# A change to a kernel

A Trainium2 kernel in raw Bass. Each change is traced through the code before it is run; then its result is given, and at the end why.

## The inputs

From the reference program:

~~~python
D_MODEL = 1024
BATCH = 1
SEQ = 256
DEPTH = 2
MEM_LEN = 256
HEAD_DIM = 64
SELF_WIDTH = 3 * D_MODEL // 4
N_MOBA_HEADS = SELF_WIDTH // HEAD_DIM
N_DIFF_HEADS = SELF_WIDTH // (2 * HEAD_DIM)
N_MEM_HEADS = 4
MEM_WIDTH = N_MEM_HEADS * HEAD_DIM
A_IN = 3 * SELF_WIDTH + MEM_WIDTH
B_IN = SELF_WIDTH + MEM_WIDTH
D_FF = 4 * D_MODEL
MOBA_BLOCK = 256
MOBA_TOPK = 3
Q_BLOCK = 128
MOBA_Q_CHUNK = 32
ROPE_THETA = 10000.0
EPS = 1e-6
NEG = -1e30
N_A_LAYERS = DEPTH // 2
N_B_LAYERS = DEPTH - N_A_LAYERS
DEPTH_2 = 1
CHUNK = 64
MIX_WIDTH = D_MODEL
A_WIDTH = MIX_WIDTH // 2
B_WIDTH = MIX_WIDTH - A_WIDTH
A_HEADS = A_WIDTH // HEAD_DIM
B_HEADS = B_WIDTH // HEAD_DIM
KV_LATENT = 128
IDX_HEADS = 4
IDX_DIM = 32
TOPK_MAX = 256
NUM_BUCKETS = 32
MAX_DISTANCE = 128
ROPE_BASE = 10000.0
RMS_EPS = 1e-6
GN_EPS = 1e-5
FFN_HIDDEN = ((-(-(8 * D_MODEL) // 3) + 255) // 256) * 256
IN_WIDTH = sum(IN_SIZES)
IN_OFFSETS = [int(o) for o in np.cumsum(IN_SIZES)[:-1]]
def setup_inputs(seed=0):
    out = dict(first_inputs(seed))
    for name, value in second_inputs(seed + 1).items():
        if name != "x":
            out[name + "_2"] = value
    return out
def setup_inputs(seed=0):
    import zlib
    import numpy as np
    out = dict(_drawn_inputs(seed))
    spreads = {}
    factors = {'a_lambda': 3.282,
     'a_mem_norm': 8.0,
     'kv_norm': 4.868,
     'b_norm_attn': 8.0,
     'b_mem_norm': 8.0,
     'q_norm_w_2': 8.0,
     'k_norm_w_2': 8.0,
     'kv_norm_w_2': 6.984,
     'rel_bias_2': 5.981,
     'ret_gn_w_2': 7.887,
     'ret_gn_b_2': 6.938,
     'norm2_w_2': 4.229}
    for name, (base, spread) in spreads.items():
        noise = np.random.default_rng([zlib.crc32(name.encode()), seed]).standard_normal(out[name].shape)
        drawn = base * np.exp(spread * noise) if base else spread * noise
        out[name] = __import__('jax').numpy.asarray(drawn.astype(out[name].dtype))
    for name, factor in factors.items():
        out[name] = (out[name] * factor).astype(out[name].dtype)
    return out
~~~

## The kernel

This version passes the check below. Parts that the changes do not touch are left out, as marked.

~~~python
from contextlib import ExitStack
import math
import numpy as np
import concourse.bass as bass
from concourse import mybir
# ... lines 6 to 11 stand in the diff
P = 128
TOK = 256
NT = TOK // P
D = 1024
KT = D // P
DH = 64
COLS = 512
UK = 4
RING = 4
FRING = 3
AHEAD = 3
# ... lines 23 to 26 left out
FCHUNK = 256
FCHUNKS = FFN // FCHUNK
EPS = 1e-6
GN_EPS = 1e-5
# ... lines 31 to 42 left out
SMALL = 292
# ... lines 44 to 46 left out
def shape_tables():
    half = DH // 2
# ... lines 49 to 69 left out
def build(nc, A, out):
# ... lines 71 to 89 left out
    STEPS = []
    count = Step()
    count.t, count.hi, count.chunk, count.s, count.o, count.resid = 0, 0, 0, 0, 0, 0
    count.rstd, count.rope, count.exp, count.relu2, count.osq, count.ss = 0, 0, 0, 0, 0, 0
    count.decayed, count.w, count.dots, count.rope_read = 0, 0, 0, 0
    count.up = 0
    free = {}
    def add(kind):
        st = Step()
        st.kind = kind
        STEPS.append(st)
        return st
    ctx = ExitStack()
    with ctx:
        def sb(name, shape, dt=F32):
            return ctx.enter_context(nc.sbuf_tensor(name, shape, dt))
        def sem(name):
            return ctx.enter_context(nc.semaphore(name))
# ... lines 108 to 113 left out
        o_nat = sb("o_nat", [P, NT, D])
        zq = sb("zq", [P, 2, NT, COLS])
        rt = sb("rope_tmp", [P, 2, COLS])
# ... lines 117 to 120 left out
        memkv = sb("memkv", [P, 2, COLS])
        rope1 = sb("rope1_sb", [P, NT, 4 * 32])
        rope2 = sb("rope2_sb", [P, NT, 4 * 32])
        ident = sb("ident", [P, P])
# ... lines 125 to 131 stand in the diff
        qkn = sb("qkn", [P, 2, DH])
        wukv = sb("wukv", [P, 2, DH])
        dec = sb("dec", [P, NT, 16])
# ... lines 135 to 140 stand in the diff
        mem_nat = o_nat
        hidden = zq[:, 0, :, :]
        crosses, squares = ([zq[:, s, q, :].rearrange("p (b n) -> p b n", b=2) for q in range(2)] for s in range(2))
        zs = o_nat[:, 0, 0:2 * SMALL].rearrange("p (t n) -> p t n", t=2)
        sn = o_nat[:, 1, 0:768].rearrange("p (t b n) -> p t b n", t=2, b=3)
        relu_dots = wT[:, :, :].rearrange("p a b -> p (a b)").rearrange("p (h n) -> p h n", h=4)
        score = [o_nat[:, 0, SMALL + 4:SMALL + 4 + P], e[:, 1, COLS - TOK:COLS]]
        work = wT[:, 1, COLS - TOK:COLS]
        btoep = [memkv[:, :, :].rearrange("p a b -> p (a b)").rearrange("p (h n) -> p h n", h=4),
# ... lines 150 to 155 stand in the diff
        lamprod = rt[:, 0, 256:384].rearrange("p (a d) -> p a d", a=2)
        onehot = e[0:32, 0, :]
        biasvec = e[0:8, 1, :]
        grow = [qk[0:len(group) * KT, 23 - i, 0:P] for i, group in enumerate((GAINS[:FIRST], GAINS[FIRST:]))]
        headq = qk[:, 0:16, :].rearrange("p (b c) n -> p b c n", c=2)
        ncol = [0]
        def col(n):
            ncol[0] += n
            assert ncol[0] <= STATS, ncol
            return stat[:, ncol[0] - n:ncol[0]]
        pb = lambda n: ctx.enter_context(nc.psum_tensor(n, [P, 2, COLS], F32))
        Pp, Tp, Sp, Op = pb("proj"), pb("turn"), pb("score"), pb("outp")
        Pb, Tb, Sb, Ob = ([pair[:, i, :] for i in range(2)] for pair in (Pp, Tp, Sp, Op))
# ... lines 169 to 178 left out
        chunk_evac = sem("chunk_evac")
        rope_done = sem("rope_done")
        rope_read = sem("rope_read")
        s_full = sem("s_full")
# ... lines 183 to 185 left out
        o_full = sem("o_full")
        osq_done = sem("osq_done")
        o_evac = sem("o_evac")
# ... lines 189 to 200 left out
        sel_done = sem("sel_done")
        kava_done = sem("kava_done")
        ka_done = sem("ka_done")
        sn_done = sem("sn_done")
# ... lines 205 to 213 stand in the diff
        x_normed = sem("x_normed")
        dve_chain = sem("dve_chain")
        pool_chain = sem("pool_chain")
        heads_zeroed = sem("heads_zeroed")
        consts_made = sem("consts_made")
# ... lines 219 to 222 left out
        gains_landed, gn_landed = [sem(f"gains_landed{i}") for i in range(2)], sem("gn_landed")
        bias_vec, bias_stored = sem("bias_vec"), sem("bias_stored")
# ... lines 225 to 234 left out
        def turn_operand(src, half, gains, ready, set_free, cols=None):
            st = add("turn_operand")
            st.src, st.half, st.gains, st.ready, st.set_free = src, half, gains, ready, set_free
            st.use, st.hi = [t_use(), t_use()], count.hi
            count.hi += 2
            return st.use
        split_next = [0]
        def split(u):
            while split_next[0] <= u:
                st = add("split")
                st.u = split_next[0]
                split_next[0] += 1
        def multiply(u, lhs, k0, use, bank, start, stop, hold=False, tiles=range(NT)):
            st = add("multiply")
            st.u, st.lhs, st.k0, st.use, st.bank, st.start = u, lhs, k0, use, bank, start
            st.stop, st.freed, st.tiles = stop, [free[bank, t] for t in range(NT)] if start else None, tiles
            if not hold:
                split(u + AHEAD)
        def multiply_around(action, *a):
            multiply(*a, hold=True, tiles=[0])
            done = action()
            multiply(*a, hold=True, tiles=[1])
            return done
        def half_around(action, us, h, lhs, use, bank="P"):
            done = multiply_around(action, us[h], lhs, UK * h, use, bank, h == 0, h == 1)
            split(us[h] + AHEAD)
            return done
        def evacuate(u, pieces, scale, slot_free=None, silu=False, bank="P"):
            st = add("evacuate")
            st.u, st.pieces, st.scale, st.chunk = u, pieces, scale, count.chunk
            st.slot_free, st.silu, st.bank = slot_free, silu, bank
            for t in range(NT):
                free[bank, t] = (chunk_evac, 2 * count.chunk + t + 1)
            count.chunk += 1
            return st
        def rope_chunk(u, slot, table, scale, slot_free, bank="P"):
# ... lines 271 to 278 left out
        def rope(slot, n, table):
# ... lines 280 to 325 left out
        def mix(it):
            count.w += 1
            it.w = count.w
            st = add("mix")
            st.it = it
# ... lines 331 to 353 left out
        def statistics(src, ready, factor=None, kind="plain"):
# ... lines 355 to 365 left out
        zfree = [None, None]
# ... lines 367 to 375 left out
        def out_units(w, rows=(0, 512)):
            return [unit(w, r, [(c, COLS)]) for r in rows for c in (0, COLS)]
# ... lines 378 to 399 left out
        def rope_ready(r):
            return lambda t: (rope_done, 2 * r + t + 1)
        ev = evacuate(memA[1], mem_pieces(0), rs_mem)
# ... lines 403 to 411 left out
        zfree[0] = mkA + 1
# ... lines 413 to 417 left out
        ev = evacuate(vm[1], [((0, 256), lambda t: v[:, t, 512:768]), ((256, 512), lambda t: zq[:, 0, t, 0:256])],
                      rs_x, slot_free=zfree[0])
# ... lines 420 to 424 left out
        zfree[1] = h_use[0] + 1
        multiply(v0[0], 0, 0, x1[0], "P", True, False, hold=True, tiles=[0])
        d = [diff_item(0, 0), diff_item(0, 1)]
        qm_use = turn_heads(zq[:, 0], [0, 1], heads(0, 6, 2), chunk_ready(ev.chunk))[-1]
        zfree[0] = qm_use + 1
        multiply(v0[0], 0, 0, x1[0], "P", True, False, hold=True, tiles=[1])
# ... lines 431 to 436 left out
        ev = evacuate(v0[1], [((0, 512), lambda t: v[:, t, 0:512])], rs_x)
# ... lines 438 to 451 left out
        r2 = rope_chunk(qk2[1], 0, rope1, rs_x, zfree[0])
        h_use.append(turn_heads(zq[:, 1], [0, 1, 2, 3], qk_pieces(2), rope_ready(r1.rope))[-1])
        zfree[1] = h_use[1] + 1
# ... lines 455 to 458 left out
            multiply(memB[h], 1, UK * h, mB[h], "P", h == 0, h == 1, hold=True, tiles=[t])
# ... lines 460 to 462 left out
        zfree[0] = h_use[2] + 1
# ... lines 464 to 479 left out
        ev = evacuate(memB[1], mem_pieces(1), rs_mem, slot_free=zfree[1])
# ... lines 481 to 513 left out
        zfree[1] = mkB + 1
# ... lines 515 to 557 left out
        sc, base = mlp(A["a_w_up"][0], A["a_w_down"][0], 1, uses_a, r, g_at("a_norm_mlp"))
        a0, r1, last = mlp_end(base, g_at("b_norm_attn"), sc)
# ... lines 560 to 568 left out
        xb = [a0, a1]
# ... lines 570 to 578 left out
        zfree[1] = qm_use + 1
# ... lines 580 to 585 left out
        zfree[0] = q_use + 1
# ... lines 587 to 590 left out
        zfree[1] = k_use + 1
# ... lines 592 to 596 left out
        ev = evacuate(kv1[1], [((0, 256), lambda t: zq[:, 0, t, 0:256]), ((256, 512), lambda t: v[:, t, 0:256])],
                      rs_b, slot_free=zfree[0])
# ... lines 599 to 604 left out
        zfree[0] = k2_use + 1
# ... lines 606 to 608 left out
        ev = evacuate(v1[1], [((0, 512), lambda t: v[:, t, 256:768])], rs_b)
# ... lines 610 to 619 left out
        (uses_a, r), _ = finish_attention(A["b_w_out"][0], c[8:12], o8, q0[1], 1, g_at("b_norm_mlp"), v_all,
                                          lambda: None)
        st = add("late_loads")
        st.o = count.o
        sc, base = mlp(A["b_w_up"][0], A["b_w_down"][0], 0, uses_a, r, g_at("b_norm_mlp"))
        a0, r1, last = mlp_end(base, g_at("norm1_w_2"), sc)
# ... lines 626 to 630 left out
        qb, vb, qa, gb = (chunk_units(w, [(c, COLS)]) for c in (at, at + 2 * COLS, 0, at + 3 * COLS))
# ... lines 632 to 634 left out
        xb = [a0, a1]
        add("bias_load").u = last
        rs_2 = statistics(x, (resid_done, r1.r + 2), kind="final", factor=a1 + 1)
        mul_chunk_half(sm, 0, 0, xb)
        add("normed_statistics").st = rs_2
        mul_chunk_half(sm, 1, 0, xb)
        ev = evacuate(sm[1], [((0, SMALL), lambda t: zs[:, t, :])], rs_2)
        small = add("small_norm")
        small.chunk, small.ss, small.rs = ev.chunk, col(2), col(2)
# ... lines 644 to 656 stand in the diff
            per = COLS // n
            st = add("index_scores")
            st.t, st.n, st.per, st.use, st.banks, st.dots = t, n, per, sn_use, [], count.dots
            st.m8, st.ind = col(8), col(4)
            for b in range(4 // per):
# ... lines 662 to 670 stand in the diff
        def retention_out(p):
# ... lines 672 to 678 stand in the diff
            st = add("select")
            st.st, st.rounds = ix, (first, last)
        def step(kind, of):
            add(kind).st = of
        def tile(us, h, t, use):
            multiply(us[h], 0, UK * h, use[h], "P", h == 0, h == 1, hold=True, tiles=[t])
        tile(vb, 0, 0, xb)
        i0 = index_scores(0)
        kava = add("shared_kv")
        kava.use, kava.s, kava.ss, kava.rs = sn_use, s_use((kava_done, 1)), col(2), col(2)
# ... lines 689 to 759 stand in the diff
        multiply(ua, 1, UK, o2, "P", True, False, hold=True, tiles=[1])
        mix(d[4]); mix(d[5]); turn_weights(d[4]); turn_weights(d[5])
        d += [idx_item(2, 1), idx_item(3, 1)]
# ... lines 763 to 796 left out
        st = add("ffn")
        st.base, st.uset, st.hset, st.t0, st.hi0 = fbase, 1, 0, count.t, count.hi
        st.relu0, st.rs = count.relu2, rs_f
        st.freed = {b: [free[b, t] for t in range(NT)] for b in "PSO"}
        st = add("store")
        st.u, st.rs, st.r = len(UNITS) - 1, rs_f, count.resid
# ... lines 803 to 817 left out
        block = ctx.enter_context(nc.Block())
        @block.sync
        def _(sp):
            def load(u):
# ... lines 822 to 824 left out
                dst = shaped(raw, u)
# ... lines 826 to 864 left out
            def load_constants():
                load_gains(1)
                def spread(dst, src):
                    sp.dma_start(dst, src.partition_broadcast(P)).then_inc(consts_landed, 16)
# ... lines 869 to 904 left out
            last = STEPS[-1]
            for i, (half, t) in enumerate((c, t) for c in range(2) for t in range(NT)):
                sp.wait_ge(resid_done, last.r + i + 1)
# ... lines 908 to 911 left out
        def _(pool):
            chain = [0]
            def behind(ins):
                chain[0] += 1
                ins.then_inc(pool_chain, 1)
                pool.wait_ge(pool_chain, chain[0])
            def inverse_rms(dst, ss, n, eps=EPS):
                width = dst.shape[1]
                var, r2 = newton[:, 0, 0:width], newton[:, 1, 0:width]
                behind(pool.tensor_scalar(var, ss, 1.0 / n, eps, ALU.mult, ALU.add))
                behind(pool.tensor_tensor(dst, var, minus_half[:, 0:width], ALU.pow))
                behind(pool.tensor_tensor(r2, dst, dst, ALU.mult))
                behind(pool.tensor_tensor(r2, r2, var, ALU.mult))
                behind(pool.tensor_scalar(r2, r2, -0.5, 1.5, ALU.mult, ALU.add))
                return pool.tensor_tensor(dst, dst, r2, ALU.mult)
            sums = [0]
            def inverse_of_sums(dst, ss, n, eps=EPS):
                sums[0] += 1
                pool.wait_ge(sum_done, sums[0])
                inverse_rms(dst, ss, n, eps).then_inc(inverse_done, 1)
            for st in STEPS:
                if st.kind == "setup":
                    behind(pool.memset(ident[:], 0.0))
# ... lines 935 to 941 stand in the diff
                    pool.affine_select(out=identb[:], in_=identb[:], compare_op=ALU.not_equal, fill=1.0, base=0,
                                       pattern=[[-1, P]], channel_multiplier=1).then_inc(consts_made, 1)
                    pool.affine_select(out=flip[:], in_=flip[:], compare_op=ALU.not_equal, fill=1.0 / SCALE,
# ... lines 945 to 952 stand in the diff
                    pool.dma_start(bias_dram, biasvec).then_inc(bias_stored, 16)
                elif st.kind == "lambda":
                    pool.wait_ge(lam_done, 1)
                elif st.kind == "statistics":
# ... lines 957 to 962 left out
                    if st.what == "final":
                        pool.wait_ge(ss_done, st.sums + 2)
                        behind(inverse_rms(st.r2, st.ss2, D))
                        pool.tensor_tensor(st.rs, st.rs, st.r2, ALU.mult).then_inc(rstd_done, 1)
                elif st.kind == "diff_norm":
                    pool.wait_ge(osq_done, st.items[1].osq)
                    inverse_rms(st.ors, st.oss, P).then_inc(inverse_done, 1)
# ... lines 970 to 991 stand in the diff
                if u >= N_UNITS:
                    return
                act.wait_ge(landed[slot[u]], 32 * fills[u])
                if prev[u] is not None:
                    act.wait_ge(mul_done, 2 * prev[u] + 2)
                act.activation(shaped(whi, u), shaped(raw, u), ACT.Copy).then_inc(hi_done, 1)
            def split_hi_loop(u, j, j0, per):
                act.wait_ge(landed[slot[u]], j * 32 + (32 * fills[u] - 32 * j0))
                act.wait_ge(mul_done, j * (2 * per) + (2 * prev[u] + 2 - 2 * per * j0))
                act.activation(shaped(whi, u), shaped(raw, u), ACT.Copy).then_inc(hi_done, 1)
# ... lines 1002 to 1014 left out
            def copy_crosses(multiplied, pairs):
                for q, pair in enumerate(pairs):
                    act.wait_ge(mul_done, multiplied + (q + 1))
                    act.activation(crosses[q], pair[:, :, TOK:2 * TOK], ACT.Copy).then_inc(up_copied, 1)
# ... lines 1019 to 1037 left out
            def silu(st, multiplied, bank=Pb):
# ... lines 1039 to 1044 left out
            banks = {"P": Pb, "S": Sb, "O": Ob}
            for st in STEPS:
# ... lines 1047 to 1082 left out
                elif st.kind == "evacuate":
                    act.wait_ge(rstd_done, st.scale.n_done)
                    for t in range(NT):
# ... lines 1086 to 1088 left out
                        for i, ((a, b), dst) in enumerate(st.pieces):
                            ins = act.activation(dst(t), banks[st.bank][t][:, a:b], ACT.Silu if st.silu else ACT.Copy,
                                                 scale=st.scale.rs[:, t:t + 1])
# ... lines 1092 to 1100 left out
                elif st.kind == "turn_weights":
# ... lines 1102 to 1106 left out
                    act.activation(wT[:, it.buf, 0:m], Tb[it.use % 2][:, 0:m], ACT.Copy)\
                       .then_inc(t_evac[it.use % 2], 1)
                elif st.kind == "small_norm":
                    act.wait_ge(heads_zeroed, 2)
                elif st.kind == "scores":
                    it = st.it
                    act.wait_ge(nmax_done, it.i + 1)
                    if it.i == 0:
                        act.wait_ge(bias_stored, 16)
                    if it.before:
                        act.wait_ge(t_full, it.before.use + 1)
                    for c in range(2):
                        dst = e[:, it.buf, c * it.n:(c + 1) * it.n]
                        src = Sb[it.s % 2][:, c * it.n:(c + 1) * it.n]
# ... lines 1121 to 1123 left out
                elif st.kind == "attend":
                    it = st.it
                    if it.kind == "diff":
                        act.wait_ge(o_full, it.o + 1)
# ... lines 1128 to 1130 left out
                elif st.kind == "late_loads":
                    act.wait_ge(o_evac, st.o)
                    act.dma_start(fgb, A["final_norm"].partition_broadcast(P)).then_inc(late_landed, 16)
# ... lines 1134 to 1137 left out
                elif st.kind == "gain_load":
                    act.wait_ge(t_full, st.free)
                    for i, g in enumerate(("ret_gn_w_2", "ret_gn_b_2")):
                        act.dma_start(gn[:, i, :], A[g][0].partition_broadcast(P)).then_inc(gn_landed, 16)
                elif st.kind == "index_scores":
                    for b in range(4 // st.per):
                        s = st.banks[b][0]
                        act.wait_ge(s_full, s + 1)
                        if st.t == 1 and b == 0:
                            act.wait_ge(dots_used, 1)
# ... lines 1148 to 1160 stand in the diff
                    act.wait_ge(s_full, s + 1)
                    for t in range(NT):
                        act.activation(sn[:, t, 1, 0:DH], Sb[s % 2][:, t * P:t * P + DH], ACT.Copy)
                        ins = act.activation(v[:, t, 512:512 + DH], Sb[s % 2][:, t * P + DH:t * P + P], ACT.Copy)
# ... lines 1165 to 1171 left out
                elif st.kind == "ffn":
                    act.wait_ge(rstd_done, st.rs.n_done)
# ... lines 1174 to 1180 left out
        def _(pe):
# ... lines 1182 to 1198 left out
            banks = {"P": Pb, "S": Sb, "O": Ob}
# ... lines 1200 to 1286 left out
                pe.wait_ge(lo_done, at(u0 + 3, 3))
                ffn_down(st, u0 + 2, 0, first, False, between)
            for st in STEPS:
                if st.kind == "setup":
# ... lines 1291 to 1297 stand in the diff
                elif st.kind == "turn_operand":
                    wait(st.ready)
                    for b in range(2):
                        n = st.use[b]
# ... lines 1302 to 1305 left out
                elif st.kind == "multiply":
                    if isinstance(st.use, tuple):
                        wait(st.use)
                    else:
                        wait_turned(st.use)
# ... lines 1311 to 1324 left out
                elif st.kind == "scores":
# ... lines 1326 to 1331 left out
                    S = Sb[it.s % 2]
# ... lines 1333 to 1357 left out
                elif st.kind == "attend":
# ... lines 1359 to 1363 left out
                    O = Ob[it.o % 2]
                    for c in range(1 if it.kind == "diff" else 2):
                        for k in range(nk):
                            b = c * nk + k
                            wt = wT[:, it.buf, b * P:(b + 1) * P]
                            h = 2 * it.pair + c
                            dst = O[:, c * DH:(c + 1) * DH]
                            if it.kind == "diff":
                                val, dst = v[:, k, it.pair * P:(it.pair + 1) * P], O[:, 0:P]
# ... lines 1373 to 1379 left out
                    ins.then_inc(o_full, 1)
                elif st.kind == "up_first":
                    wait_turned(st.use)
# ... lines 1383 to 1393 left out
                elif st.kind == "index_scores":
                    wait_turned(st.use)
                    for b, (s, freed) in enumerate(st.banks):
# ... lines 1397 to 1401 left out
                        ins.then_inc(s_full, 1)
                elif st.kind == "shared_kv":
                    wait_turned(st.use)
# ... lines 1405 to 1409 left out
                    ins.then_inc(s_full, 1)
                elif st.kind == "retention_scores":
                    wait_turned(st.use)
                    for a, (s, freed) in enumerate(st.banks):
                        wait(freed)
                        n = TOK - a * P
                        for c in range(2):
                            ins = pe.matmul(Sb[s % 2][:, c * n:(c + 1) * n], headq[:, 4 + st.p, c, tok(a)],
                                            qk[:, Q_QB + st.p, a * P:TOK], start=True, stop=True)
# ... lines 1419 to 1432 stand in the diff
                elif st.kind == "ffn":
                    ffn_chunk(st, 0, 0, True)
                    with pe.Fori(1, FCHUNKS - 2) as j:
# ... lines 1436 to 1442 left out
        def _(dve):
            chain = [0]
            def behind(ins):
                chain[0] += 1
                ins.then_inc(dve_chain, 1)
                dve.wait_ge(dve_chain, chain[0])
            def split_lo(u, hi=None):
                if u >= N_UNITS:
# ... lines 1451 to 1456 stand in the diff
                dve.wait_ge(inverse_done, inverses[0])
            def square_relu(st, j, pairs, before=None):
                for q, pair in enumerate(pairs):
# ... lines 1460 to 1462 left out
                    dve.tensor_tensor(squares[q], pair[:, :, 0:TOK], crosses[q], ALU.add).then_inc(up_added, 1)
# ... lines 1464 to 1467 left out
            def squares_lo(st, j, k0):
                for q in range(2):
                    dve.wait_ge(up_hi, j * 2 + (st.up0 + q + 1))
                    ks = slice(k0 + 2 * q, k0 + 2 * q + 2)
                    dve.tensor_tensor(set_lo[st.uset][:, ks, :], squares[q], set_hi[st.uset][:, ks, :],
                                      ALU.subtract).then_inc(up_lo, 1)
# ... lines 1474 to 1478 left out
            def hidden_lo(st, j, k0, per):
                for b in range(2):
                    dve.wait_ge(t_hi, j * 2 + (st.hi0 + b + 1))
                    ks = slice(k0 + per * b, k0 + per * b + per)
                    dve.tensor_tensor(set_lo[st.uset][:, ks, :], Tb[(st.t0 + b) % 2][:, 0:per * TOK]
                                      .rearrange("p (k n) -> p k n", k=per), set_hi[st.uset][:, ks, :],
                                      ALU.subtract).then_inc(t_evac[(st.t0 + b) % 2], 1)
# ... lines 1486 to 1505 left out
            def turn_pairs(st, t, nh, src, scale, t1, t2):
# ... lines 1507 to 1511 left out
                for i in range(2):
                    sin = st.table[:, t, 64 + 32 * i:96 + 32 * i].unsqueeze(1).broadcast_to([P, nh, DH // 2])
                    last = dve.scalar_tensor_tensor(out=halves(t2)[:, :, i, :], in0=halves(src)[:, :, 1 - i, :],
# ... lines 1515 to 1541 left out
            for st in STEPS:
# ... lines 1543 to 1600 left out
                elif st.kind == "scores":
                    it = st.it
                    dve.wait_ge(s_full, it.s + 1)
                    S = Sb[it.s % 2][:, 0:2 * it.n].rearrange("p (c n) -> p c n", c=2)
# ... lines 1605 to 1619 left out
                elif st.kind == "attend":
                    it = st.it
                    O = Ob[it.o % 2][:, 0:P]
                    at = it.pair * P + (SELF if it.kind == "mem" else 0)
                    dst = o_nat[:, it.t, at:at + P]
                    if it.kind != "diff":
                        dve.wait_ge(o_full, it.o + 1)
                        dve.wait_ge(w_done, it.w)
                        dve.tensor_tensor(heads_view(dst, 2), heads_view(O, 2), spread(it.rs, DH), ALU.mult)\
                           .then_inc(o_evac, 1)
                elif st.kind == "diff_norm":
                    wait_inverse()
                    for it in st.items:
                        dve.scalar_tensor_tensor(out=o_nat[:, it.t, it.pair * P:(it.pair + 1) * P],
                                                 in0=Ob[it.o % 2][:, 0:P], scalar=it.ors, in1=subln[:],
                                                 op0=ALU.mult, op1=ALU.mult).then_inc(o_evac, 1)
                elif st.kind == "residual":
                    if st.scale is not None:
                        dve.wait_ge(rstd_done, st.scale.n_done)
# ... lines 1639 to 1648 left out
                elif st.kind == "mlp":
# ... lines 1650 to 1652 left out
                        mlp_chunk(st, j, 1)
                    mlp_chunk(st, CHUNKS - 2, CHUNKS - 2, last=True)
                elif st.kind == "query_norm":
# ... lines 1656 to 1664 stand in the diff
                elif st.kind == "small_norm":
                    for t in range(NT):
                        dve.wait_ge(chunk_evac, 2 * st.chunk + t + 1)
# ... lines 1668 to 1670 left out
                    ins.then_inc(sum_done, 1)
# ... lines 1672 to 1680 left out
                elif st.kind == "shared_key_sum":
# ... lines 1682 to 1686 left out
                    ins.then_inc(sum_done, 1)
# ... lines 1688 to 1696 left out
                elif st.kind == "index_sum":
# ... lines 1698 to 1700 left out
                    dve.wait_ge(dots_done, ix.dots + len(ix.banks))
# ... lines 1702 to 1711 left out
                elif st.kind == "select":
# ... lines 1713 to 1715 left out
                    for r in range(*st.rounds):
                        behind(dve.max(ix.m8, bufs[r % 2]))
                        behind(dve.match_replace(bufs[1 - r % 2], ix.m8, bufs[r % 2], TAKEN))
# ... lines 1719 to 1740 stand in the diff
                        at = 512 + st.p * P
                        ins = dve.tensor_tensor(heads_view(o_nat[:, t, at:at + P], 2),
# ... lines 1743 to 1777 stand in the diff
                    with dve.Fori(1, FCHUNKS - 2) as j:
                        ffn_chunk(st, j, 1)
                    ffn_chunk(st, FCHUNKS - 2, FCHUNKS - 2)
                    hidden_lo(st, FCHUNKS - 1, 2, 1)
                elif st.kind == "store":
                    dve.wait_ge(rstd_done, st.rs.n_done)
# ... lines 1784 to 1800 left out
~~~

## The check

Each version is built for the chip and then run in the instruction-level simulator with its race detector on. The run must end, and the outputs must be finite and agree with the reference within bounds. A version can fail by a data race, a semaphore race, a deadlock, NaN or inf, wrong values, a read of memory that it has not written, or a refusal by the build. The simulator fills memory that was never written with NaN and refuses most reads of bytes that still belong to an earlier tile.

## Change 1, to the kernel above

~~~diff
--- before.py
+++ after.py
@@ -6,6 +6,7 @@
 F32 = mybir.dt.float32
 F32R = mybir.dt.float32r
 BF16 = mybir.dt.bfloat16
+I32 = mybir.dt.int32
 ACT = mybir.ActivationFunctionType
 ALU = mybir.AluOpType
 AX_X = mybir.AxisListType.X
@@ -125,7 +126,6 @@
         identb = sb("identb", [P, P], BF16)
         cmask = sb("cmask", [P, P], BF16)
         flip = sb("flip", [P, P])
-        tri = sb("tri", [P, P])
         gcol = sb("gcol", [P, len(GAINS) * KT])
         subln = sb("subln", [P, P])
         kvn = sb("kvn", [P, P])
@@ -135,6 +135,7 @@
         selmask = sb("selmask", [P, NT, TOK], BF16)
         stat = sb("stat", [P, STATS])
         newton = sb("newton", [P, 2, 16])
+        newton_dve = sb("newton_dve", [P, 2, 16])
         minus_half = sb("minus_half", [P, 16])
         junk1 = sb("junk1", [P, P], BF16)
         rel8 = sb("rel8", [32, 8])
@@ -150,6 +151,7 @@
                  set_lo[1][:, 0:4, :].bitcast(F32)]
         fgb = qk[:, 16:20, :].rearrange("p a b -> p (a b)")
         gn = zq[:, 0, :, :]
+        ret = [[rt[:, 0, :], rt[:, 1, 0:TOK]], [e[:, 0, :], e[:, 1, 0:TOK]]]
         query_sq = zq[:, 1, :, :]
         junk = wT[:, :, :].rearrange("p a b -> p (a b)").bitcast(BF16).rearrange("p (t n) -> p t n", t=NT)
         lamrow = rt[:, 0, 0:256].rearrange("p (a b d) -> p a b d", a=2, b=2)
@@ -205,9 +207,9 @@
         qn_done = sem("qn_done")
         qsq_done = sem("qsq_done")
         decayed = sem("decayed")
-        yc_done = sem("yc_done")
+        masked = sem("masked")
+        v_centered = sem("v_centered")
         ysq_done = sem("ysq_done")
-        yn_done = sem("yn_done")
         ob_done = sem("ob_done")
         sum_done = sem("sum_done")
         inverse_done = sem("inverse_done")
@@ -644,13 +646,13 @@
         mul_chunk_half(kb, 1, 0, xb, "S")
         rk = rope_chunk(kb[1], 1, rope2, rs_2, zfree[1], "S")
         mul_chunk_half(qb, 0, 0, xb, "O")
-        INDEX_BLOCK = [8, 10, 9, 11]
+        INDEX_BLOCK = [0, 2, 1, 3]
         index_q = lambda h: (lambda t: qk[32 * h:32 * h + 32, INDEX_BLOCK[h]:INDEX_BLOCK[h] + 1, tok(t)])
         def turn_small():
             return turn_heads(sn[:, :, :, :].rearrange("p t b n -> p t (b n)"), [0, 1, 2],
                               [(slice(32 * h, 32 * h + 32), slice(0, 1), index_q(h)) for h in range(4)] +
                               pairs(1, Q_IK, 2), lambda t: (sn_done, t + 1))[-1]
-        sn_use = half_around(turn_small, qb, 1, 0, xb[1], "O")
+        sn_use = multiply_around(turn_small, qb[1], 0, UK, xb[1], "O", False, True)
         rq = rope_chunk(qb[1], 0, rope2, rs_2, zfree[0], "O")
         def index_scores(t):
             n = P * (t + 1)
@@ -662,9 +664,9 @@
                 count.dots += 1
                 st.banks.append(s_use((dots_done, count.dots)))
             return st
-        def retention_scores(p, after):
+        def retention_scores(p):
             st = add("retention_scores")
-            st.p, st.use, st.banks, st.after = p, max(kb_use, qb_use), [], after
+            st.p, st.use, st.banks = p, max(kb_use, qb_use), []
             for a in range(2):
                 count.decayed += 1
                 st.banks.append(s_use((decayed, count.decayed)))
@@ -672,7 +674,9 @@
             st = add("retention_out")
             st.p, st.need = p, vr_need
             st.o, st.o_free = o_use()
+            ret_out.append(st.o)
             return o_full, st.o + 1
+        ret_out = []
         def idx_item(p, t):
             return scores("idx", p, t, p, qk[:, Q_KA, :], max(ka_use, qa_use))
         def select(ix, first, last):
@@ -689,71 +693,72 @@
         va_need = (kava_done, 1)
         step("index_sum", i0)
         step("shared_key_sum", kava)
+        split(qb[1] + AHEAD)
         tile(vb, 0, 1, xb)
-        split(vb[0] + AHEAD)
-        i1 = index_scores(1)
         kb_use = turn_heads(zq[:, 1], [0, 1, 2, 3], heads(0, 4, 4), rope_ready(rk.rope))[-1]
         zfree[1] = kb_use + 1
-        step("index_sum", i1)
         tile(vb, 1, 0, xb)
-        select(i0, 0, 4)
-        step("shared_key_norm", kava)
         qb_use = turn_heads(zq[:, 0], [0, 1, 2, 3], pairs(0, Q_QB, 4), rope_ready(rq.rope))[-1]
         zfree[0] = qb_use + 1
+        i1 = index_scores(1)
+        step("shared_key_norm", kava)
+        step("index_sum", i1)
         tile(vb, 1, 1, xb)
-        split(vb[1] + AHEAD)
         ev = evacuate(vb[1], [((0, 512), lambda t: v[:, t, 0:512])], rs_2)
-        vr_need = (chunk_evac, 2 * ev.chunk + 2)
-        retention_scores(0, rope_ready(rq.rope)(1))
+        center = add("center_values")
+        center.chunk, center.mu = ev.chunk, col(16)
+        vr_need = (v_centered, 2)
+        retention_scores(0)
+        split(vb[0] + AHEAD)
         tile(qa, 0, 0, xb)
+        select(i0, 0, 4)
         r = retention_out(0)
-        retention_scores(1, r)
+        retention_scores(1)
         select(i0, 4, 8)
         tile(qa, 0, 1, xb)
-        split(qa[0] + AHEAD)
+        split(vb[1] + AHEAD)
         r = retention_out(1)
-        retention_scores(2, r)
+        retention_scores(2)
         ka_use = turn_heads(sn[:, :, 0, :].rearrange("p t n -> p t n"), [0], pairs(0, Q_KA, 1),
                             lambda t: (ka_done, t + 1))[-1]
         tile(qa, 1, 0, xb)
         r = retention_out(2)
-        retention_scores(3, r)
+        retention_scores(3)
+        split(qa[0] + AHEAD)
         select(i1, 0, 4)
         tile(qa, 1, 1, xb)
         ev = evacuate(qa[1], [((0, 512), lambda t: zq[:, 0, t, :])], rs_2, slot_free=zfree[0])
         qn = add("query_norm")
         qn.chunk, qn.ss, qn.rs = ev.chunk, col(16), col(16)
-        split(qa[1] + AHEAD)
         last = retention_out(3)
-        group = add("group_center")
-        group.o, group.mu, group.va, group.rs = last[1], col(16), col(16), col(16)
+        group = add("group_square")
+        group.o, group.va, group.rs = last[1], col(16), col(16)
         step("query_scale", qn)
         tile(gb, 0, 0, xb)
-        step("group_sum", group)
+        step("group_scale", group)
         tile(gb, 0, 1, xb)
-        split(gb[0] + AHEAD)
-        tile(gb, 1, 0, xb)
+        split(qa[1] + AHEAD)
         qa_use = turn_heads(zq[:, 0], [0, 1, 2, 3], heads(0, 0, 4), lambda t: (qn_done, t + 1))[-1]
         zfree[0] = qa_use + 1
         st = add("gain_load")
         st.free = zfree[0]
+        tile(gb, 1, 0, xb)
+        step("group_gain", group)
         tile(gb, 1, 1, xb)
+        evacuate(gb[1], [((0, 512), lambda t: zq[:, 1, t, :])], rs_2, slot_free=zfree[1], silu=True)
+        group.gate = (chunk_evac, 2 * count.chunk - 1)
+        step("group_gate", group)
         d = [idx_item(0, 0), idx_item(1, 0)]
-        step("group_scale", group)
-        step("group_gain", group)
         mix(d[0]); mix(d[1])
-        evacuate(gb[1], [((0, 512), lambda t: zq[:, 1, t, :])], rs_2, slot_free=zfree[1], silu=True)
-        group.gate = (chunk_evac, 2 * count.chunk)
+        ua, ub, uc, ud = out_units(A["w_out_2"][0], (512, 0))
+        o2 = turn_operand(o_nat, 1, [(None, 1, UK)], (ob_done, 2), 0)[-1]
         turn_weights(d[0]); turn_weights(d[1])
         d += [idx_item(2, 0), idx_item(3, 0)]
-        step("group_gate", group)
+        mix(d[2]); mix(d[3])
+        multiply(ua, 1, UK, o2, "P", True, False, hold=True, tiles=[0])
         attend(d[0], va_need); attend(d[1], va_need)
-        mix(d[2]); mix(d[3])
-        ua, ub, uc, ud = out_units(A["w_out_2"][0], (512, 0))
-        o2 = turn_operand(o_nat, 1, [(None, 1, UK)], (ob_done, 2), 0)[-1]
         select(i1, 4, 8)
         split(gb[1] + AHEAD)
-        multiply(ua, 1, UK, o2, "P", True, False, hold=True, tiles=[0])
         turn_weights(d[2]); turn_weights(d[3])
         d += [idx_item(0, 1), idx_item(1, 1)]
         attend(d[2], va_need); attend(d[3], va_need)
@@ -935,7 +940,6 @@
                     pool.affine_select(out=ident[:], in_=ident[:], compare_op=ALU.not_equal, fill=1.0, base=0,
                                        pattern=[[-1, P]], channel_multiplier=1).then_inc(consts_made, 1)
                     pool.memset(minus_half[:], -0.5)
-                    pool.memset(tri[:], 1.0)
                     pool.memset(flip[:], 0.0)
                     pool.memset(identb[:], 0.0)
                     behind(pool.memset(cmask[:], 0.0))
@@ -945,8 +949,6 @@
                                        base=1 - P, pattern=[[1, P]], channel_multiplier=1).then_inc(consts_made, 1)
                     pool.affine_select(out=cmask[:], in_=cmask[:], compare_op=ALU.is_ge, fill=NEG, base=0,
                                        pattern=[[-1, P]], channel_multiplier=1).then_inc(consts_made, 1)
-                    pool.affine_select(out=tri[:], in_=tri[:], compare_op=ALU.is_ge, fill=0.0, base=0,
-                                       pattern=[[1, P]], channel_multiplier=-1).then_inc(consts_made, 1)
                     pool.memset(qk[:, 0:16, :], 0.0).then_inc(heads_zeroed, 1)
                 elif st.kind == "constants":
                     pool.wait_ge(bias_vec, 1)
@@ -970,22 +972,17 @@
                 elif st.kind == "late_loads":
                     pool.wait_ge(o_evac, st.o)
                     pool.memset(qk[:, 0:16, :], 0.0).then_inc(heads_zeroed, 1)
-                elif st.kind == "query_norm":
-                    inverse_of_sums(st.rs, st.ss, DH)
+                elif st.kind == "retention_scores":
+                    for a in range(2):
+                        n = TOK - a * P
+                        pool.wait_ge(decayed, 2 * st.p + a + 1)
+                        block = ret[st.p % 2][a].rearrange("p (c n) -> p c n", c=2)[:, :, 0:P]
+                        pool.affine_select(out=block, in_=block, compare_op=ALU.is_ge, fill=0.0, base=0,
+                                           pattern=[[0, 2], [1, P]], channel_multiplier=-1).then_inc(masked, 1)
                 elif st.kind == "small_norm":
                     inverse_of_sums(st.rs, st.ss, P)
                 elif st.kind == "shared_key_sum":
                     inverse_of_sums(st.st.rs, st.st.ss, DH)
-                elif st.kind == "group_sum":
-                    inverse_of_sums(st.st.rs, st.st.va, DH, GN_EPS)
-                elif st.kind == "group_gate":
-                    y = o_nat[:, 0, 512:1024]
-                    pool.wait_ge(yn_done, 1)
-                    pool.wait_ge(gn_landed, 32)
-                    behind(pool.tensor_tensor(y, y, gn[:, 0, :], ALU.mult))
-                    behind(pool.tensor_tensor(y, y, gn[:, 1, :], ALU.add))
-                    pool.wait_ge(*st.st.gate)
-                    pool.tensor_tensor(y, y, zq[:, 1, 0, :], ALU.mult).then_inc(ob_done, 1)
         @block.scalar
         def _(act):
             def split_hi(u):
@@ -1148,13 +1145,28 @@
                         act.activation(relu_dots[:, b * st.per:(b + 1) * st.per, 0:st.n],
                                        Sb[s % 2][:, 0:st.per * st.n].rearrange("p (h n) -> p h n", h=st.per),
                                        ACT.Relu, scale=IDX_SCALE).then_inc(dots_done, 1)
+                elif st.kind == "retention_scores":
+                    for a, (s, _) in enumerate(st.banks):
+                        act.wait_ge(s_full, s + 1)
+                        n = TOK - a * P
+                        if st.p > 1:
+                            act.wait_ge(o_full, ret_out[st.p - 2] + 1)
+                        elif st.p == 0:
+                            act.wait_ge(rope_done, 2 * rq.rope + 2)
+                        else:
+                            act.wait_ge(bias_stored, 16)
+                        for c in range(2):
+                            h = 2 * st.p + c
+                            ins = act.activation(ret[st.p % 2][a][:, c * n:(c + 1) * n], Sb[s % 2][:, c * n:(c + 1) * n],
+                                                 ACT.Copy, scale=dec[:, a, 8 + h:9 + h])
+                        ins.then_inc(decayed, 1)
                 elif st.kind == "query_norm":
                     for t in range(NT):
                         act.wait_ge(chunk_evac, 2 * st.chunk + t + 1)
                         act.activation(query_sq[:, t, :], zq[:, 0, t, :], ACT.Square).then_inc(qsq_done, 1)
-                elif st.kind == "group_center":
-                    for t in range(NT):
-                        act.wait_ge(yc_done, t + 1)
+                elif st.kind == "group_square":
+                    act.wait_ge(o_evac, st.o)
+                    for t in range(NT):
                         act.activation(rt[:, t, :], o_nat[:, t, 512:1024], ACT.Square).then_inc(ysq_done, 1)
                 elif st.kind == "shared_kv":
                     s = st.s[0]
@@ -1291,7 +1303,7 @@
                     pe.wait_ge(consts_made, 1)
                     turn_gains(0)
                 elif st.kind == "constants":
-                    pe.wait_ge(consts_made, 5)
+                    pe.wait_ge(consts_made, 4)
                     turn_gains(1)
                     pe.wait_ge(consts_landed, CONSTS)
                     pe.matmul(Sb[bias_s[0] % 2][0:8, :], rel8[:], onehot, start=True, stop=True).then_inc(s_full, 1)
@@ -1419,14 +1431,14 @@
                         ins.then_inc(s_full, 1)
                 elif st.kind == "retention_out":
                     pe.wait_ge(*st.need)
-                    pe.wait_ge(decayed, 2 * st.p + 2)
+                    pe.wait_ge(masked, 2 * st.p + 2)
                     wait(st.o_free)
                     for t in range(NT):
                         for c in range(2):
                             h = 2 * st.p + c
                             for a in range(t + 1):
                                 n = TOK - a * P
-                                wt = rt[:, a, c * n + (t - a) * P:c * n + (t - a + 1) * P]
+                                wt = ret[st.p % 2][a][:, c * n + (t - a) * P:c * n + (t - a + 1) * P]
                                 dst = Ob[st.o % 2][:, t * P + c * DH:t * P + (c + 1) * DH]
                                 ins = pe.matmul(dst, wt, v[:, a, h * DH:(h + 1) * DH], start=a == 0, stop=a == t)
                     ins.then_inc(o_full, 1)
@@ -1451,6 +1463,17 @@
                     return
                 dve.wait_ge(hi_done, u + 1 if hi is None else hi)
                 dve.tensor_tensor(shaped(wlo, u), shaped(raw, u), shaped(whi, u), ALU.subtract).then_inc(lo_done, 1)
+            def inverse_rms(dst, ss, n, eps):
+                width = dst.shape[1]
+                var, r2 = newton_dve[:, 0, 0:width], newton_dve[:, 1, 0:width]
+                behind(dve.tensor_scalar(var, ss, 1.0 / n, eps, ALU.mult, ALU.add))
+                bits, half = dst.bitcast(I32), r2.bitcast(I32)
+                behind(dve.tensor_scalar(half, var.bitcast(I32), 1, None, ALU.logical_shift_right))
+                behind(dve.tensor_scalar(bits, half, -1.0, float(0x5f3759df), ALU.mult, ALU.add))
+                for _ in range(3):
+                    behind(dve.tensor_tensor(r2, dst, dst, ALU.mult))
+                    behind(dve.scalar_tensor_tensor(out=r2, in0=r2, scalar=-0.5, in1=var, op0=ALU.mult, op1=ALU.mult))
+                    behind(dve.scalar_tensor_tensor(out=dst, in0=r2, scalar=1.5, in1=dst, op0=ALU.add, op1=ALU.mult))
             inverses = [0]
             def wait_inverse():
                 inverses[0] += 1
@@ -1656,9 +1679,9 @@
                     for t in range(NT):
                         dve.wait_ge(qsq_done, t + 1)
                         ins = dve.tensor_reduce(st.ss[:, 8 * t:8 * t + 8], heads_view(query_sq[:, t, :]), AX_X, ALU.add)
-                    ins.then_inc(sum_done, 1)
+                    behind(ins)
+                    inverse_rms(st.rs, st.ss, DH, EPS)
                 elif st.kind == "query_scale":
-                    wait_inverse()
                     for t in range(NT):
                         z = heads_view(zq[:, 0, t, :])
                         dve.tensor_tensor(z, z, spread(st.st.rs[:, 8 * t:8 * t + 8], DH), ALU.mult).then_inc(qn_done, 1)
@@ -1719,22 +1742,6 @@
                     if st.rounds[1] == TOPK // MAX8:
                         dve.tensor_scalar(selmask[:, t, 0:n], bufs[0], TAKEN, NEG, ALU.not_equal, ALU.mult)\
                            .then_inc(sel_done, 1)
-                elif st.kind == "retention_scores":
-                    for a, (s, _) in enumerate(st.banks):
-                        dve.wait_ge(s_full, s + 1)
-                        n = TOK - a * P
-                        dve.wait_ge(*st.after)
-                        for c in range(2):
-                            h = 2 * st.p + c
-                            o = c * n
-                            dst, src = rt[:, a, o:o + n], Sb[s % 2][:, o:o + n]
-                            ins = dve.scalar_tensor_tensor(out=dst[:, 0:P], in0=src[:, 0:P],
-                                                           scalar=dec[:, a, 8 + h:9 + h], in1=tri[:], op0=ALU.mult,
-                                                           op1=ALU.mult)
-                            if n > P:
-                                ins = dve.tensor_scalar(dst[:, P:n], src[:, P:n], dec[:, a, 8 + h:9 + h], None,
-                                                        ALU.mult)
-                        ins.then_inc(decayed, 1)
                 elif st.kind == "retention_out":
                     dve.wait_ge(o_full, st.o + 1)
                     for t in range(NT):
@@ -1743,35 +1750,36 @@
                                                 heads_view(Ob[st.o % 2][:, tok(t)], 2),
                                                 spread(dec[:, t, 2 * st.p:2 * st.p + 2], DH), ALU.mult)
                     ins.then_inc(o_evac, 1)
-                elif st.kind == "group_center":
-                    dve.wait_ge(o_evac, st.o)
-                    for t in range(NT):
-                        y, mu = heads_view(o_nat[:, t, 512:1024]), st.mu[:, 8 * t:8 * t + 8]
+                elif st.kind == "center_values":
+                    for t in range(NT):
+                        dve.wait_ge(chunk_evac, 2 * st.chunk + t + 1)
+                        y, mu = heads_view(v[:, t, 0:512]), st.mu[:, 8 * t:8 * t + 8]
                         behind(dve.tensor_reduce(mu, y, AX_X, ALU.add))
                         behind(dve.tensor_scalar(mu, mu, 1.0 / DH, None, ALU.mult))
-                        dve.tensor_tensor(y, y, spread(mu, DH), ALU.subtract).then_inc(yc_done, 1)
-                elif st.kind == "group_sum":
+                        dve.tensor_tensor(y, y, spread(mu, DH), ALU.subtract).then_inc(v_centered, 1)
+                elif st.kind == "group_scale":
                     group = st.st
                     for t in range(NT):
                         dve.wait_ge(ysq_done, t + 1)
                         ins = dve.tensor_reduce(group.va[:, 8 * t:8 * t + 8], heads_view(rt[:, t, :]), AX_X, ALU.add)
-                    ins.then_inc(sum_done, 1)
-                elif st.kind == "group_scale":
-                    group = st.st
-                    wait_inverse()
+                    behind(ins)
+                    inverse_rms(group.rs, group.va, DH, GN_EPS)
                     for t in range(NT):
                         y = heads_view(o_nat[:, t, 512:1024])
-                        dve.tensor_tensor(y, y, spread(group.rs[:, 8 * t:8 * t + 8], DH), ALU.mult).then_inc(yn_done, 1)
+                        ins = dve.tensor_tensor(y, y, spread(group.rs[:, 8 * t:8 * t + 8], DH), ALU.mult)
+                    behind(ins)
                 elif st.kind == "group_gain":
-                    y = o_nat[:, 1, 512:1024]
-                    dve.wait_ge(yn_done, 2)
                     dve.wait_ge(gn_landed, 32)
-                    behind(dve.tensor_tensor(y, y, gn[:, 0, :], ALU.mult))
-                    behind(dve.tensor_tensor(y, y, gn[:, 1, :], ALU.add))
+                    for gain, op in ((0, ALU.mult), (1, ALU.add)):
+                        for t in range(NT):
+                            y = o_nat[:, t, 512:1024]
+                            ins = dve.tensor_tensor(y, y, gn[:, gain, :], op)
+                        behind(ins)
                 elif st.kind == "group_gate":
-                    y = o_nat[:, 1, 512:1024]
-                    dve.wait_ge(*st.st.gate)
-                    dve.tensor_tensor(y, y, zq[:, 1, 1, :], ALU.mult).then_inc(ob_done, 1)
+                    for t in range(NT):
+                        y = o_nat[:, t, 512:1024]
+                        dve.wait_ge(st.st.gate[0], st.st.gate[1] + t)
+                        dve.tensor_tensor(y, y, zq[:, 1, t, :], ALU.mult).then_inc(ob_done, 1)
                 elif st.kind == "ffn":
                     gated(st, 0, Ob)
                     ffn_chunk(st, 0, 0)
~~~

### Trace

1. The diff, in order.
- Adds `I32`, `newton_dve` and `ret`. Removes `tri`. `ret[0]` is on `rt`, `ret[1]` on `e`.
- Semaphores: adds `masked` and `v_centered`; removes `yc_done` and `yn_done`.
- `INDEX_BLOCK` moves from qk blocks 8 to 11 to blocks 0 to 3.
- `half_around` becomes `multiply_around`, with the split later. Second-layer steps are reordered.
- Pool setup loses `tri`, so the PE wait goes from 5 to 4. Pool gains causal masking and loses the query and group work.
- ACT takes the decay scaling. PE waits on `masked`.
- DVE gains an integer-seeded `inverse_rms`, value centering, and the gain and gate for both tiles.

2. Setup counts. The printed Pool increments of `consts_made` are ident, identb, flip, cmask and tri, one each. Without tri the total is 4, matching `pe.wait_ge(consts_made, 4)`. Any other wait on this semaphore, beyond the setup branch's `pe.wait_ge(consts_made, 1)`, lies in omitted lines. No printed use of `tri` remains.

3. Ring splits. `half_around` with h=1 gave the same multiply followed by `split(qb[1] + AHEAD)`. Call qb[1] unit q, so vb is q+1 and q+2, qa q+3 and q+4, gb q+5 and q+6, taking consecutive chunk units. Could a tile run before its split? `mul_chunk_half(qb, 0, ...)` reaches unit q-1+3 = q+2, covering both vb units. `split(q+3)` precedes qa[0]; `split(vb[0]+3)` gives q+4 before qa[1]; `split(vb[1]+3)` gives q+5 before gb[0]; `split(qa[0]+3)` gives q+6 before gb[1]; `split(qa[1]+3)` gives q+7 = ua before its multiply. Each reuse four units back follows issued multiplies: q+4 needs q, q+7 needs q+3. No cycle appears.

4. Index blocks. Could kb now overwrite index queries still needed by t=1? `heads(0, 4, 4)` feeds `headq` pairs 4 to 7, blocks 8 to 15. Index queries are in 0 to 3, and qa's `heads(0, 0, 4)` comes after `index_scores(1)`. Zero halves survive: h=0 and 1 use the lower 64 rows of blocks 0 and 2, h=2 and 3 the upper rows of blocks 1 and 3. This is the old parity, and qa overwrites those halves. The qb turn also moves ahead of the second index score; `Q_QB` and `Q_IK` are defined in omitted lines, so their separation is not visible. The printed lines show no overlap.

5. Retention buffers. For p=0, ACT writes `rt` after `rope_done` reaches `2 * rq.rope + 2`, the old condition. For p=1 it writes `e[:, 0, :]` and `e[:, 1, 0:256]`. Score storage is `e[:, 1, 256:512]`, disjoint. The bias store is covered by `bias_stored`, and earlier attention's e reads were followed by `t_full` waits in ACT's evacuations. For p=2 and 3, ACT waits `o_full` at `ret_out[0]+1` and `ret_out[1]+1`, the PE readers of the same buffers. `ret_out` is complete when the engine body is emitted.

6. Masking. For a=0, n=256, so each c has columns 0:128 masked and 128:256 untouched. For a=1, n=128 and both blocks are masked. Pattern `[[0, 2], [1, P]]` with multiplier -1 keeps column >= partition, exactly the removed triangle. Pool reads SBUF, legal for it. `decayed` is 1 and 2 for p=0, and 7 and 8 for p=3. Pool waits `2*p+a+1` and PE waits `masked` 2 through 8, so PE inherits the ACT writes too. S banks are released after both ACT reads by the same counts.

7. Scale source. Does ACT see `dec` landed? PE waits for CONSTS before its bias matmul's `s_full` increment, and ACT later waits on score counts beyond it. The particular load of `dec` is omitted; nothing printed puts it outside CONSTS.

8. Value centering. DVE waits each `chunk_evac`, reduces, scales by 1/64 and subtracts, with `behind` between dependent steps. `v_centered` reaches 2 before PE reads. Retention is linear over tokens and the later decay is one factor per token and head, so every output head has zero mean. Removing output centering preserves the result. Shared values start at column 512, outside 0:512.

9. Squares. ACT waits `o_evac` at `last[1]`, after PE's last retention read and DVE's evacuation. It may then overwrite `rt`, and this same wait orders later e writes after p=3's read. DVE waits `ysq_done` 1 and 2.

10. New inverse root. The question is whether the integer seed survives fp32 arithmetic. The shift is a raw-bit operation; the Trainium skill's page on DVE operands and state says logical shifts are exact. The next operation rounds numbers above 2^24, but an error of tens of low bits is only a small relative seed error. Converted to int32, the seed is positive near 1e9. Each Newton trip forms r*r, then -0.5*v*r*r, then (that+1.5)*r. Three trips take about 3.5 per cent below fp32 significance. All widths are 16, and `behind` orders every dependency. EPS and GN_EPS are preserved.

11. Inverse counts. Query and group each lose one `sum_done`, one Pool call and one DVE `wait_inverse`. The remaining small and shared-key pairs stay in order. Query squares are reduced before `qn_done`; PE's turn and ACT's T evacuation follow, so the gate may overwrite `zq[:, 1]`.

12. Gain and gate. The two ACT DMAs give `gn_landed` 32 and start after the qa transposes. DVE finishes gain and bias before the gate. For evacuation chunk c, `2 * count.chunk - 1` is 2c+1, and adding t gives 2c+1 and 2c+2. `ob_done` reaches 2 for `turn_operand`. DVE reaches this before d[0], so PE's earlier output turn cannot block its producer.

13. Shared scratch. First-tile index weights occupy wT columns 0:256, while select's work is 256:512. `index_sum(i1)` precedes the first selection, so work does not replace undigested `relu_dots`. `attend(d[0])` still precedes `turn_weights(d[2])`. The retained sn use in o_nat tile 1 also ends in `shared_key_norm` before retention writes columns 512 onward.

14. The riskiest access is ACT's p=2 or p=3 overwrite of `ret`; `act.wait_ge(o_full, ret_out[st.p - 2] + 1)` closes it. The next risks are the omitted qk offsets and omitted constant waits, neither shown to fail. The printed lines forecast a pass.

Verdict before the run: it passes the check (chance of passing: 83 in 100).

### Result

The version passed the check. It also gave the right result on a Trainium2 chip.

## Why change 1 passed

A near version produced NaN or inf:

~~~text
NonfiniteError: stat has 1 nonfinite elements, 0.048828125%
~~~

From that version to this one:

~~~diff
--- before.py
+++ after.py
@@ -647,5 +647,5 @@
         rk = rope_chunk(kb[1], 1, rope2, rs_2, zfree[1], "S")
         mul_chunk_half(qb, 0, 0, xb, "O")
-        INDEX_BLOCK = [8, 10, 9, 11]
+        INDEX_BLOCK = [0, 2, 1, 3]
         index_q = lambda h: (lambda t: qk[32 * h:32 * h + 32, INDEX_BLOCK[h]:INDEX_BLOCK[h] + 1, tok(t)])
         def turn_small():
@@ -1468,6 +1468,8 @@
                 var, r2 = newton_dve[:, 0, 0:width], newton_dve[:, 1, 0:width]
                 behind(dve.tensor_scalar(var, ss, 1.0 / n, eps, ALU.mult, ALU.add))
-                behind(dve.reciprocal(dst, var))
-                for _ in range(12):
+                bits, half = dst.bitcast(I32), r2.bitcast(I32)
+                behind(dve.tensor_scalar(half, var.bitcast(I32), 1, None, ALU.logical_shift_right))
+                behind(dve.tensor_scalar(bits, half, -1.0, float(0x5f3759df), ALU.mult, ALU.add))
+                for _ in range(3):
                     behind(dve.tensor_tensor(r2, dst, dst, ALU.mult))
                     behind(dve.scalar_tensor_tensor(out=r2, in0=r2, scalar=-0.5, in1=var, op0=ALU.mult, op1=ALU.mult))
~~~

The riskiest place is the new `inverse_rms` on DVE. Its Newton trips compute `dst * (1.5 - 0.5 * var * dst * dst)`, which settles on the positive root only from a seed near enough to it. The rule comes from the code's arithmetic: `var * seed²` must stay below 3. Above 5 the magnitude grows roughly as a cube on every trip.

The near version seeds with `dve.reciprocal(dst, var)`, so `var * seed²` equals 1/var. A mean square under 1/3 turns the sign, and one under 1/5 diverges; twelve trips can overflow it. The message reports one nonfinite element of `stat`, 0.048828125 per cent, which is 1 in 2048 = 128 x 16. That is the shape of a `col(16)` slice, such as `st.rs` or `group.rs`. The likely reading is one token and head with a small variance. The message does not name the call. The near version also differs in `INDEX_BLOCK = [8, 10, 9, 11]`: the moved key turn writes blocks 8 to 15 before `index_scores(1)` reads them. That is a second fault, but it would replace finite index queries by finite keys, so it does not explain the nonfinite element.

The passing lines shift the bits of `var` right by one and subtract them from `float(0x5f3759df)`. The seed is then within a few per cent of the root for any positive normal `var`, and `eps` keeps `var` positive. The Trainium skill's page on DVE operands and state calls logical shifts exact on the 32-bit lane. The subtraction rounds values above 2^24 by tens of units, a negligible relative error in the seed. Three trips then suffice.

The trace in hindsight. The forecast was right. Step 10 decided it: it followed the shift, the rounded subtraction and the conversion to int32, and three trips do take about 3.5 per cent below fp32 precision. It did not state how small a variance the seed must survive, the point the near version shows.

Step 13 is put too widely. The use of `sn` does not end in `shared_key_norm`: the turn for `ka_use` still reads `sn[:, :, 0, :]` after `retention_out(1)`. Those are columns 0:128 and 384:512 of `o_nat` tile 1, below the columns that retention writes, so the step's conclusion holds. 

Step 4 left the `Q_QB` and `Q_IK` offsets to omitted lines, step 7 the load of `dec`, and step 5 ACT's `t_full` waits before `e` is reused. Step 2 left other waits on `consts_made` open. The pass and the chip's right result settle these for the inputs run.

To carry over. When an inverse square root by Newton trips is moved to another engine, check the seed against the smallest variance that can reach it: a reciprocal seed with this iteration diverges for a variance below 1/5, while the bit-shift seed stays near the root for positive normal values.
